# One adaptive hybrid attention layer with four gated branches and output projection

A Trainium2 kernel in Tile, and a series of changes to it. Each change is traced through the code, then its result is given.

The kernel normalises and modulates x, projects it into four attention branches A, B, C and D, gates and merges their outputs, and applies an output projection. The projections in `mm3` run on TensorE with operands split into a float32r high part and a low remainder; ScalarE writes the high part and GpSimd the remainder, from weight pieces that the sync queue loads into two `wst` slots. While `md.on` is set, engine calls are not emitted but recorded by `note`, which derives predecessors from overlapping boxes per tensor name in `hist`. `schedule` then simulates the five engines with modelled times, holds the first touch of each pooled tile until a slot of its tag is free, and `issue` emits the calls in order of simulated start. Semaphores and actual slots are assigned when that emitted stream is built.

## The inputs

The reference program's inputs, by name, type and shape:

~~~text
x: float32 [1, 1024, 1024]
c: float32 [1, 1024]
w_ada: float32 [1, 1024, 3072]
b_ada: float32 [1, 3072]
norm_g: float32 [1, 1024]
w_in: float32 [1, 1024, 3724]
cmp_pos: float32 [1, 2, 32, 64]
cmp_w1: float32 [1, 2, 2048, 64]
cmp_w2: float32 [1, 2, 64, 64]
sink: float32 [1, 4]
w_merge: float32 [1, 4, 1024, 1024]
w_br: float32 [1, 4, 256, 1024]
w_out: float32 [1, 1024, 1024]
final_g: float32 [1024]
~~~

## The kernel

This version passes the check below. Parts that the changes do not touch are left out, as marked.

~~~python
from contextlib import ExitStack
import numpy as np
import concourse.bass as bass
import concourse.tile as tile
from concourse import mybir
from concourse._compat import with_exitstack
F32 = mybir.dt.float32
F32R = mybir.dt.float32r
AF = mybir.ActivationFunctionType
ALU = mybir.AluOpType
PSUM = bass.MemoryType.PSUM
P = 128
S = 1024
D = 1024
NT = S // P
KC = D // P
HD = 64
NH = 4
SLOPES = [2.0 ** (-2 * (h + 1)) for h in range(NH)]
NEG = -1e30
TINY = 1e-30
RMS_EPS = 1e-6
LN_EPS = 1e-5
A_Q, A_KC, A_VC, A_KS, A_VS, A_KW, A_VW, A_G, A_Z = 0, 256, 320, 384, 448, 512, 576, 640, 652
B_Q, B_K, B_V, B_Z = 908, 1164, 1292, 1420
C_Q, C_K, C_V, C_Z = 1676, 1932, 2188, 2444
D_Q, D_K, D_V, D_Z = 2700, 2956, 3212, 3468
NV = 268
KB_ID, KB_DB, KB_ROW, KB_NS, KB_QS, KB_IS, KB_N = 0, 128, 384, 385, 393, 395, 399
KD_DM, KD_XI, KD_ZE, KD_N = 0, 512, 768, 772
KW_N = 672
def shape_constants():
# ... lines 33 to 60 left out
    ks = np.where(d >= 0, -d, NEG).astype(f)
    kw = np.zeros((P, KW_N), f)
    c = np.arange(640)
    d = i[:, None] + 512 - c[None, :]
    kw[:, :640] = np.where((d >= 0) & (d < 512), -d, NEG)
    c = np.arange(32)
    d = i[:, None] - 32 * (c[None, :] - 28) - 31
    kw[:, 640:] = np.where(d >= 0, -d, NEG)
    return kb, km, kd, ks, kw, g_chunk
G_CHUNK = shape_constants()[5]
def chunks(w):
    if w <= 512:
        return [(0, w)]
    if w == 640:
        return [(0, 320), (320, 320)]
    return [(0, 512), (512, w - 512)]
class Op:
    __slots__ = ("eng", "calls", "dur", "lat", "preds", "succs", "tiles", "prio", "start", "step")
    def __init__(self, eng, prio, step):
        self.eng, self.prio, self.step = eng, prio, step
        self.calls, self.dur, self.lat = [], 0.0, 0.0
        self.preds, self.succs, self.tiles = set(), [], []
class Program:
    LATS = {
        "pe": {"pe": 0.0, "act": 197.0, "dve": 197.0, "pool": 224.0, "sp": 200.0},
        "act": {"pe": 281.0, "act": 148.0, "dve": 148.0, "pool": 170.0, "sp": 200.0},
        "dve": {"pe": 256.0, "act": 198.0, "dve": 127.0, "pool": 203.0, "sp": 200.0},
        "pool": {"pe": 280.0, "act": 200.0, "dve": 200.0, "pool": 97.0, "sp": 200.0},
        "sp": {},
    }
    LAT = 200.0
    def __init__(self):
        self.on = False
        self.ops, self.hist, self.tile_of, self.tags = [], {}, {}, {}
        self.step, self.rank = 0, 0
        self.bulk = False
        self.weights = None
    def new_tile(self, ap, tag, bufs):
        t = {"tag": tag, "left": 0, "end": 0.0, "idx": None, "pre": not self.on}
        self.tile_of[ap.tensor.name] = t
        g = self.tags.setdefault(tag, {"bufs": bufs, "tiles": [], "next": 0, "ends": []})
        g["tiles"].append(t)
    @staticmethod
    def box(ap):
        stride, n = ap.ap[0]
        if str(ap.space) == bass.MemoryType.PSUM:
            return ap.tensor.name, 0, 128, 0, 1 << 30
        p0, f0 = divmod(ap.offset, stride)
        lo = hi = f0
        for st, k in ap.ap[1:]:
            if st > 0:
                hi += st * (k - 1)
            else:
                lo += st * (k - 1)
        return ap.tensor.name, p0, p0 + n, lo, hi + 1
    def cost(self, eng, name, out, ins, kw):
        n = 1
        for d in out.shape[1:]:
            n *= d
        psum = any(str(a.space) == bass.MemoryType.PSUM for a in ins + [out])
        cols = sum(1 for a in ins[1:] if a.shape[-1] == 1 and len(a.shape) == 2 and n > 1)
        if eng == "pe":
            m = kw["rhs"] if "rhs" in kw else out
            n = 1
            for d in m.shape[1:]:
                n *= d
            if "rhs" in kw and m.dtype == F32:
                return max(214.0, n * 1.668)
            w = kw["lhsT"] if "rhs" in kw else None
            key = w and (w.tensor.name, w.offset, w.ap)
            same, self.weights = key is not None and key == self.weights, key
            return n * 0.4167 if same else max(107.0, n * 0.4167)
        if eng == "act":
            return (52 if psum else 93) + 0.833 * max(n, ins[0].shape[-1]) + 93 * cols
        if eng == "dve":
            if name == "reciprocal":
                return 69 + 6.25 * n
            if name == "bn_stats":
                return 131.0
            fast = not psum and name in ("tensor_scalar", "tensor_copy")
            return 69 + n * (0.521 if fast else 1.042) + 61 * cols
        if name == "tensor_scalar":
            return 161 + 0.833 * n + 83 * cols
        if name == "memset":
            return 36 + 0.833 * n
        pw = 320.0 if ALU.pow in kw.values() or any(a is ALU.pow for a in self.args) else 0.0
        return 148 + 2.104 * n + pw
    def note(self, eng, name, fn, args, kw):
        self.args = args
        aps = [a for a in list(args) + list(kw.values()) if isinstance(a, bass.AP)]
        out, ins = (aps[0], aps[1:]) if aps else (None, [])
        outs = [out] if aps else []
        if "accum_out" in kw:
            outs.append(kw["accum_out"])
        if name == "tensor_tensor_reduce":
            outs.append(ins[-1])
        last = self.ops[-1] if self.ops else None
        if eng == "pe" and last is not None and last.eng == "pe" and last.step == self.step:
            op = last
        else:
            self.rank += 1
            op = Op(eng, (self.bulk == (eng == "pe"), self.rank), self.step)
            self.ops.append(op)
        i = len(self.ops) - 1
        op.calls.append((fn, args, kw))
        if name == "dma_start":
            n = 4
            for d in out.shape:
                n *= d
            op.dur, op.lat = 60.0, 2300.0 + n / 250.0
        elif aps:
            op.dur += self.cost(eng, name, out, ins, kw)
        else:
            op.dur += 1300.0
        for w, ap in [(False, a) for a in ins] + [(True, a) for a in outs]:
            if str(ap.space) == bass.MemoryType.DRAM:
                continue
            b = self.box(ap)
            h = self.hist.setdefault(b[0], [])
            keep = []
            for j, jw, q0, q1, g0, g1 in h:
                if (w or jw) and q0 < b[2] and b[1] < q1 and g0 < b[4] and b[3] < g1:
                    if j != i:
                        op.preds.add(j)
                    if w and b[1] <= q0 and q1 <= b[2] and b[3] <= g0 and g1 <= b[4]:
                        continue
                keep.append((j, jw, q0, q1, g0, g1))
            keep.append((i, w) + b[1:])
            self.hist[b[0]] = keep
            t = self.tile_of.get(b[0])
            if t is not None and not any(t is y for y in op.tiles):
                op.tiles.append(t)
                t["left"] += 1
                t["idx"] = i
    def run(self, gen):
        for _ in gen or ():
            self.step += 1
        self.step += 1
    def schedule(self):
        import heapq
        ops = self.ops
        for i, op in enumerate(ops):
            for j in op.preds:
                ops[j].succs.append(i)
        for g in self.tags.values():
            live = [t for t in g["tiles"] if t["idx"] is not None]
            pre = [t for t in live if t["pre"]]
            g["free"] = g["bufs"] - len(pre)
            g["q"] = [t for t in live if not t["pre"]]
            g["ends"] = []
        left = [len(op.preds) for op in ops]
        ready = [0.0] * len(ops)
        engs = ("pe", "act", "dve", "pool", "sp")
        free = dict.fromkeys(engs, 0.0)
        fut = {e: [] for e in engs}
        now = {e: [] for e in engs}
        parked = {}
        def gate(i):
            t = 0.0
            new = [x for x in ops[i].tiles if not x["pre"]]
            for x in new:
                g = self.tags[x["tag"]]
                need = sum(1 for y in new if y["tag"] == x["tag"])
                if not any(y is x for y in g["q"][:need]):
                    parked.setdefault(x["tag"], []).append(i)
                    return None
                if g["free"] < need:
                    k = need - max(g["free"], 0)
                    if len(g["ends"]) < k:
                        parked.setdefault(x["tag"], []).append(i)
                        return None
                    t = max(t, sorted(g["ends"])[k - 1] + self.LAT)
            return t
        def offer(i):
            t = gate(i)
            if t is not None:
                heapq.heappush(fut[ops[i].eng], (max(ready[i], t), ops[i].prio, i))
        for i in range(len(ops)):
            if left[i] == 0:
                offer(i)
        done = 0
        order = []
        while done < len(ops):
            best = None
            for e in engs:
                while fut[e] and fut[e][0][0] <= free[e]:
                    _, p, i = heapq.heappop(fut[e])
                    heapq.heappush(now[e], (p, i))
                if now[e]:
                    t = free[e]
                elif fut[e]:
                    t = fut[e][0][0]
                else:
                    continue
                if best is None or t < best[0]:
                    best = (t, e)
            assert best is not None, "no instruction can go on"
            t, e = best
            if not now[e]:
                while fut[e] and fut[e][0][0] <= t:
                    _, p, i = heapq.heappop(fut[e])
                    heapq.heappush(now[e], (p, i))
            _, i = heapq.heappop(now[e])
            op = ops[i]
            new = [x for x in op.tiles if not x["pre"]]
            if new:
                g = gate(i)
                if g is None:
                    continue
                if g > t:
                    heapq.heappush(fut[e], (g, op.prio, i))
                    continue
            op.start = t
            end = t + op.dur
            free[e] = end
            order.append(i)
            done += 1
            touched = set()
            for x in new:
                x["pre"] = True
                g = self.tags[x["tag"]]
                g["q"] = [y for y in g["q"] if y is not x]
                if g["free"] > 0:
                    g["free"] -= 1
                else:
                    g["ends"].remove(min(g["ends"]))
                touched.add(x["tag"])
            for x in op.tiles:
                x["left"] -= 1
                x["end"] = max(x["end"], end + op.lat)
                if x["left"] == 0:
                    self.tags[x["tag"]]["ends"].append(x["end"])
                    touched.add(x["tag"])
            for j in op.succs:
                lat = op.lat or self.LATS[e].get(ops[j].eng, 0.0)
                ready[j] = max(ready[j], end + lat)
                left[j] -= 1
                if left[j] == 0:
                    offer(j)
            for tag in touched:
                for j in parked.pop(tag, []):
                    offer(j)
        order.sort(key=lambda i: (ops[i].start, i))
        return order
    def issue(self):
        names = []
        for i in self.schedule():
            op = self.ops[i]
            for fn, args, kw in op.calls:
                r = fn(*args, **kw)
                names.append((r, op, len(op.calls)))
        self.trace = names
class Engine:
    def __init__(self, prog, eng, which):
        self._p, self._e, self._w = prog, eng, which
    def __getattr__(self, name):
        f, p, w = getattr(self._e, name), self._p, self._w
        def call(*a, **k):
            if not p.on:
                return f(*a, **k)
            p.note(w, name, f, a, k)
        return call
class Pool:
    def __init__(self, prog, pool, bufs):
        self._m, self._p, self._b = prog, pool, bufs
    def tile(self, shape, dt, name, tag=None, bufs=None):
        kw = {} if bufs is None else {"bufs": bufs}
        ap = self._p.tile(shape, dt, name=name, **({} if tag is None else {"tag": tag}), **kw)
        if tag is not None:
            self._m.new_tile(ap, (id(self), tag), bufs or self._b)
        return ap
@with_exitstack
def hybrid_kernel(ctx: ExitStack, tc: tile.TileContext, x, c, w_ada, b_ada, norm_g, w_in, cmp_pos,
                  cmp_w1, cmp_w2, sink, w_merge, w_br, w_out, final_g, kb, km, kd, ks, kw, out):
    nc = tc.nc
    md = Program()
    te, ve, se, po, sy = (Engine(md, e, n) for e, n in ((nc.tensor, "pe"), (nc.vector, "dve"), (nc.scalar, "act"),
                                                        (nc.gpsimd, "pool"), (nc.sync, "sp")))
    def pool(stack, name, bufs, **kw):
        return Pool(md, stack.enter_context(tc.tile_pool(name=name, bufs=bufs, **kw)), bufs)
    cst = ctx.enter_context(tc.tile_pool(name="cst", bufs=1))
    small = pool(ctx, "small", 4)
    wp = pool(ctx, "wp", 2)
    hp = ctx.enter_context(tc.tile_pool(name="hp", bufs=1))
    kbt = cst.tile([P, KB_N], F32, name="kbt")
    ident = kbt[:, KB_ID:KB_ID + P]
    identr = cst.tile([P, P], F32R, name="identr")
    maskr = cst.tile([P, P], F32R, name="maskr")
    mod = cst.tile([P, 24], F32, name="mod")
    silc = cst.tile([P, KC], F32, name="silc")
    sinks = cst.tile([P, NH], F32, name="sinks")
    gates = cst.tile([P, NT, 12], F32, name="gates")
    mhalf = cst.tile([P, 2], F32, name="mhalf")
    kkc = cst.tile([P, 32], F32R, name="kkc")
    llc = cst.tile([P, 32], F32R, name="llc")
    vcr = cst.tile([32, P], F32R, name="vcr")
    post = cst.tile([P, 32], F32, name="post")
    w2t = cst.tile([P, HD], F32, name="w2t")
    hh = hp.tile([P, KC, S], F32R, name="hh")
    hl = hp.tile([P, KC, S], F32R, name="hl")
    w_in_v = w_in[0].rearrange("(k p) c -> p k c", p=P)
    stg = {}
    class Piece:
        def __init__(self, dma, split):
            self.dma, self.split, self.t = dma, split, None
    class Loads:
        def __init__(self):
            self.q, self.nd, self.ns = [], 0, 0
        def dma_upto(self, n):
            while self.nd < min(n, len(self.q)):
                pc = self.q[self.nd]
                pc.t = wp.tile([P, 1024], F32, name=f"wst{self.nd}", tag="wst")
                pc.dma(pc.t)
                self.nd += 1
        def split_upto(self, n):
            while self.ns < n:
                self.dma_upto(self.ns + 1)
                pc = self.q[self.ns]
                pc.split(pc.t)
                self.ns += 1
                self.dma_upto(self.ns + 2)
    st = Loads()
    items = []
    def split_to(hi, lo, src, n):
        se.activation(hi, src, AF.Copy)
        k = hi.shape[1] // 2
        for a in (slice(0, k), slice(k, 2 * k)):
            po.tensor_tensor(lo[:, a], src[:, a], hi[:, a].bitcast(F32), ALU.subtract)
    class Item:
        def __init__(self, cost):
            self.cost, self.gen, self.after = cost, None, None
        def add(self, dma, split):
            st.q.append(Piece(dma, split))
            self.last = len(st.q)
    def add_item(cost):
        it = Item(cost)
        it.idx = len(items)
        items.append(it)
        return it
    def mtile_weights(it, srcs):
        def dma(t):
            o = 0
            v = t[:, :KC * P].rearrange("p (k c) -> p k c", c=P)
            for ap, n in srcs:
                sy.dma_start(v[:, :, o:o + n], ap)
                o += n
        def split(t):
            it.hi = wp.tile([P, KC, P], F32R, name=f"whi{it.idx}", tag="whi")
            it.lo = wp.tile([P, KC, P], F32R, name=f"wlo{it.idx}", tag="wlo")
            split_to(it.hi.rearrange("p k c -> p (k c)"), it.lo.rearrange("p k c -> p (k c)"), t[:, :KC * P], KC * P)
        it.add(dma, split)
    def win(o, n=P):
        return (w_in_v[:, :, o:o + n], n)
    emitted = set()
    def run_items(its):
        for it in its:
            st.split_upto(it.last)
            nxt = items[it.idx + 1] if it.idx + 1 < len(items) else None
            n = 0
            for d in it.gen():
                n += 1
                if n == it.mid and nxt is not None and nxt.gen is not None:
                    st.split_upto(nxt.last)
                yield d
            emitted.add(it)
    def mm3(ps, hi, lo, n0, first=True, last=True):
        sl = slice(n0, n0 + 512)
        for k in range(KC):
            yield [ps, hi, lo] if k == 0 else []
            te.matmul(ps, lhsT=hi[:, k, :], rhs=hh[:, k, sl], start=(k == 0), stop=False)
            te.matmul(ps, lhsT=hi[:, k, :], rhs=hl[:, k, sl], start=False, stop=False)
            te.matmul(ps, lhsT=lo[:, k, :], rhs=hh[:, k, sl], start=False, stop=(k == KC - 1))
    fstack = ctx.enter_context(ExitStack())
    fp = fstack.enter_context(tc.tile_pool(name="fp", bufs=1, side="right"))
    FA = fp.tile([P, 8, S], F32, name="FA")
    ac = ctx.enter_context(ExitStack())
    sp_pool = pool(ac, "sp", 4)
    pools = {"sp": sp_pool}
    def mitem(srcs, evac, done=None):
        it = add_item(10400.0)
        mtile_weights(it, srcs)
        it.mid = 8
        def halves(n):
            ps = pools["d"].tile([P, 512], F32, name=f"d{it.idx}_{n}", tag="d")
            yield from mm3(ps, it.hi, it.lo, n * 512)
            evac(ps, n)
        def gen():
            for n in range(2):
                yield from halves(n)
            if done is not None:
                yield from done()
        it.gen, it.halves = gen, halves
        return it
    def q_item(col, q0, q1, scale):
        def evac(ps, n):
            sl = slice(n * 512, n * 512 + 512)
            s0 = scale if isinstance(scale, float) else scale[0:64]
            s1 = scale if isinstance(scale, float) else scale[64:128]
            se.activation(q0()[0:64, sl], ps[0:64], AF.Copy, scale=s0)
            se.activation(q1()[64:128, sl], ps[64:128], AF.Copy, scale=s1)
            ve.scalar_tensor_tensor(q0()[64:128, sl], ps[0:64], s0, q0()[0:64, sl].bitcast(F32), op0=ALU.mult, op1=ALU.subtract)
            ve.scalar_tensor_tensor(q1()[0:64, sl], ps[64:128], s1, q1()[64:128, sl].bitcast(F32), op0=ALU.mult, op1=ALU.subtract)
        return mitem([win(col)], evac)
    def ck_item(col, kk0, kk1, klo):
        def evac(ps, n):
            sl = slice(n * 512, n * 512 + 512)
            se.activation(kk0()[0:64, sl], ps[0:64], AF.Copy)
            se.activation(kk1()[64:128, sl], ps[64:128], AF.Copy)
            sy.dma_start(kk0()[64:128, sl].bitcast(F32), kk0()[0:64, sl].bitcast(F32))
            sy.dma_start(kk1()[0:64, sl].bitcast(F32), kk1()[64:128, sl].bitcast(F32))
            ve.tensor_tensor(klo()[0:64, sl], ps[0:64], kk0()[0:64, sl].bitcast(F32), ALU.subtract)
            ve.tensor_tensor(klo()[64:128, sl], ps[64:128], kk1()[64:128, sl].bitcast(F32), ALU.subtract)
        return mitem([win(col)], evac)
    def k2_item(srcs, kk0, ll0, kk1, ll1):
        def evac(ps, n):
            sl = slice(n * 512, n * 512 + 512)
            for a, b, kk, ll in ((0, 64, kk0(), ll0()), (64, 0, kk1(), ll1())):
                r, o = slice(a, a + 64), slice(b, b + 64)
                se.activation(kk[r, sl], ps[r], AF.Copy)
                ve.tensor_tensor(ll[r, sl], ps[r], kk[r, sl].bitcast(F32), ALU.subtract)
                sy.dma_start(kk[o, sl].bitcast(F32), kk[r, sl].bitcast(F32))
                sy.dma_start(ll[o, sl].bitcast(F32), ll[r, sl].bitcast(F32))
        return mitem(srcs, evac)
    def v_item(col, vout, tmp, is_d):
        def evac(ps, n):
            se.activation(tmp[:, n * 512:n * 512 + 512], ps, AF.Copy)
        def done():
            for g in range(2):
                ps = pools["d"].tile([P, 512], F32, name=f"vt{col}_{g}", tag="d")
# ... lines 490 to 495 left out
                else:
                    for e in range(2):
                        v = vout()[:, e, 4 * g:4 * g + 4, :]
                        se.activation(v[:, :, 0:64], src[:, :, 64 * e:64 * e + 64], AF.Copy)
                        ve.tensor_tensor(v[:, :, 64:128], src[:, :, 64 * e:64 * e + 64], v[:, :, 0:64].bitcast(F32), ALU.subtract)
        return mitem([win(col)], evac, done)
    def f_item(col, dst, scale):
        def evac(ps, n):
            se.activation(dst[:, n * 512:n * 512 + 512], ps, AF.Copy, scale=scale)
        return mitem([win(col)], evac)
    def z_item(col, y):
        def evac(ps, n):
            t = pools["t1"].tile([P, 512], F32, name=f"z{col}_{n}", tag="t1")
            sl = slice(n * 512, n * 512 + 512)
            se.activation(t, ps, AF.Tanh, scale=0.5)
            ve.scalar_tensor_tensor(t, t, 1.0, ps, op0=ALU.add, op1=ALU.mult)
            po.tensor_tensor(y[:, sl], y[:, sl], t, ALU.mult)
        return mitem([win(col)], evac)
    R = {}
    def rs(i):
        return lambda: R["q"][i] if i in R["q"] else R["m"](i)
    Fs = [FA[:, i, :] for i in range(8)]
    YSLOT = {("C", 0): 0, ("D", 0): 1, ("C", 1): 2, ("D", 1): 3, ("A", 0): 4, ("A", 1): 5, ("B", 0): 7, ("B", 1): 6}
    Y = {k: Fs[v] for k, v in YSLOT.items()}
    CQ = [(0, 1), (7, 8)]
    CK = [(2, 3, 4), (9, 10, 11)]
    CV = [5, 0]
    DQ, DK, DV, DKST, VT = Fs[4], Fs[5], Fs[6], Fs[7], Fs[3]
    DV3 = DV.rearrange("p (t c) -> p t c", c=P)
    AQ = [(0, 1), (6, 11)]
    AK = (2, 3, 4, 5)
    BQ = [(0, 1), (6, 11)]
    BK = (2, 3, 4, 5)
# ... lines 529 to 531 left out
    for p in range(2):
# ... lines 533 to 535 left out
        it_d.append([f_item(D_Q + P * p, DQ, 0.125), f_item(D_K + P * p, DK, 1.0),
                     v_item(D_V + P * p, lambda: DV3, VT, True)])
    it_v = add_item(22000.0)
    it_v.mid = 24
    def vab_piece(k0, k1):
        def dma(t):
            v = t[:, :(k1 - k0) * NV].rearrange("p (k c) -> p k c", c=NV)
            o = 0
            for col, n in ((A_VS, 64), (A_VW, 64), (B_V, 128), (A_G, 12)):
                sy.dma_start(v[:, :, o:o + n], w_in_v[:, k0:k1, col:col + n])
                o += n
        def split(t):
            w = R["w"]
            a, b = k0 * NV, k1 * NV
            split_to(w[:, a:b], w[:, KC * NV + a:KC * NV + b], t[:, :b - a], b - a)
        it_v.add(dma, split)
# ... lines 552 to 554 left out
    def vab_gen():
# ... lines 556 to 559 left out
        for t in range(NT):
            ps = pools["d"].tile([P, 512], F32, name=f"vab{t}", tag="d")
# ... lines 562 to 574 left out
        ve.tensor_scalar(g, g, 1.0, None, op0=ALU.add)
        ve.reciprocal(g, g)
    it_v.gen = vab_gen
    it_aq = [None, None]
    it_aq[0] = q_item(A_Q, rs(AQ[0][0]), rs(AQ[0][1]), qs[0])
    W1S = (4, 5, 7, 4)
    def w1_load(i):
        t = Fs[W1S[i]].rearrange("p (r o) -> p r o", o=P)
        if i < 3:
            po.memset(t[0:64, :, 64:128], 0.0)
            po.memset(t[64:128, :, 0:64], 0.0)
        for j in range(2):
            b = slice(64 * j, 64 * j + 64)
            sy.dma_start(t[b, :, b], cmp_w1[0, j].rearrange("(r d) o -> d r o", d=HD)[:, 8 * i:8 * i + 8, :])
        return t
    def cmp_evac(ps, n):
        if n == 0:
            R["w1"] = [w1_load(i) for i in range(3)]
        ve.tensor_tensor(Fs[6][:, n * 512:n * 512 + 512].rearrange("p (c r) -> p c r", r=32),
                         ps.rearrange("p (c r) -> p c r", r=32),
                         post[:, None, :].to_broadcast([P, 16, 32]), ALU.add)
    def cmp_done():
        zb = Fs[6].rearrange("p (c r) -> p c r", r=32)
        pj = pools["s"].tile([P, 512], F32, name="cj", tag="s")
# ... lines 599 to 605 left out
        sg = small.tile([P, 32], F32, name="sg", tag="sg", bufs=1)
        se.activation(sg, o, AF.Exp, scale=-1.0)
        ve.tensor_scalar(sg, sg, 1.0, None, op0=ALU.add)
        ve.reciprocal(sg, sg)
        ve.tensor_tensor(sg, sg, o, ALU.mult)
        pk = pools["s"].tile([P, 512], F32, name="ckc", tag="s")
        pv = pools["s"].tile([P, 512], F32, name="cvc", tag="s")
        yield [pk, pv, sg]
        te.matmul(pk[0:64, 0:32], lhsT=w2t[0:64], rhs=sg[0:64], start=True, stop=True)
        te.matmul(pv[0:32, 0:64], lhsT=sg[64:128], rhs=w2t[64:128], start=True, stop=True)
        se.activation(kkc[0:64], pk[0:64, 0:32], AF.Copy)
# ... lines 617 to 633 left out
    def gen2(a, b):
        for n in range(2):
            if n == 1:
                yield "H"
            yield from a.halves(n)
            yield from b.halves(n)
# ... lines 640 to 653 left out
    M = {}
    wo_v = w_out[0].rearrange("(k p) c -> p k c", p=P)
    def wo_piece(it, half, j):
        def dma(t):
            sy.dma_start(t[:, :1024].rearrange("p (k c) -> p k c", k=2),
                         wo_v[:, 2 * j:2 * j + 2, half * 512:half * 512 + 512])
        def split(t):
            hi, lo = M["wo"][half]
            g = M["gateb"][:, None, half * 512:half * 512 + 512].to_broadcast([P, 2, 512])
            t3 = t[:, :1024].rearrange("p (k c) -> p k c", k=2)
            ve.tensor_tensor(t3, t3, g, ALU.mult)
            split_to(hi[:, 2 * j:2 * j + 2, :].rearrange("p k c -> p (k c)"),
                     lo[:, 2 * j:2 * j + 2, :].rearrange("p k c -> p (k c)"), t[:, :1024], 1024)
        it.add(dma, split)
    def ada_piece(it, k):
        def dma(t):
            sy.dma_start(t[:, :1024], w_ada[0, k * P:(k + 1) * P, 2 * D:3 * D])
        def split(t):
            g = M["gacc"]
            if k == 0:
                ve.tensor_scalar(g, t[:, :1024], silc[:, 0:1], None, op0=ALU.mult)
            else:
                ve.scalar_tensor_tensor(g, t[:, :1024], silc[:, k:k + 1], g, op0=ALU.mult, op1=ALU.add)
        it.add(dma, split)
    for i, br in enumerate("CDAB"):
# ... lines 679 to 681 left out
        for m in range(8):
# ... lines 683 to 685 left out
            def gen(it=it, i=i, br=br, m=m):
# ... lines 687 to 691 left out
                def out_part(n):
                    sl = slice(n * 512, n * 512 + 512)
                    pq = pools["p"].tile([P, 512], F32, name=f"p{i}_{m}_{n}", tag="p")
# ... lines 695 to 704 left out
                for n in range(2):
                    ps = pools["g"].tile([P, 512], F32, name=f"g{i}_{m}_{n}", tag="g")
                    yield from mm3(ps, it.hi, it.lo, n * 512)
                    ts[n] = M["tp"].tile([P, 512], F32, name=f"mt{i}_{m}_{n}", tag="mt")
# ... lines 709 to 744 left out
    def load_x(t):
        xts[t] = sp_pool.tile([P, S], F32, name=f"xt{t}", tag="sp")
        sy.dma_start(xts[t], x[0, t * P:(t + 1) * P, :])
    def norm_x(t, psum, tag, junk):
        xt = xts.pop(t)
        late = t >= 4
        ss = small.tile([P, 4], F32, name=f"ss{t}", tag="ss", bufs=2)
# ... lines 752 to 761 left out
        for g in range(2):
            tp = psum.tile([P, 512], F32, name=f"xp{t}_{g}", tag=tag)
# ... lines 764 to 784 left out
    with ExitStack() as pc:
        pp = pc.enter_context(tc.tile_pool(name="pp", bufs=1))
        px = pc.enter_context(tc.tile_pool(name="px", bufs=12))
# ... lines 788 to 790 left out
        rows = pp.tile([40, P], F32, name="rows")
# ... lines 792 to 794 left out
        posr = pp.tile([32, P], F32, name="posr")
# ... lines 796 to 803 left out
        tp = ps_x.tile([P, 512], F32, name="tp_rows", tag="xp")
        te.transpose(tp[:, :40], rows, ident[:40, :40])
        cols = pp.tile([P, 40], F32, name="cols")
        ve.tensor_copy(cols, tp[:, :40])
        tp = ps_x.tile([P, 512], F32, name="tp_pos", tag="xp")
# ... lines 809 to 811 left out
        e = pp.tile([P, 8], F32, name="e_c")
# ... lines 813 to 816 left out
        one = pp.tile([P, 1], F32, name="one")
        po.memset(one, 1.0)
        macc = [pp.tile([P, 512], F32, name=f"macc{j}") for j in range(4)]
        pm = ps_x.tile([P, 512], F32, name="pm", tag="pm", bufs=1)
# ... lines 821 to 823 left out
        for j in (0, 2, 1, 3):
            for k in range(KC):
                wt = px.tile([P, 512], F32, name=f"wad{j}_{k}", tag="wad")
# ... lines 827 to 842 left out
    with ac:
        rp = ac.enter_context(tc.tile_pool(name="rp", bufs=1))
# ... lines 845 to 852 left out
        RA = rp.tile([P, 5, S], F32R, name="RA")
        RV = rp.tile([P, 4, S], F32R, name="RV")
        RQ = [rp.tile([P, S], F32R, name=f"RQ{i}") for i in range(1)]
        RW = rp.tile([P, 2, S], F32R, name="RW")
# ... lines 857 to 869 left out
        def uid():
            cnt[0] += 1
            return cnt[0]
        def pv_blocks(y, groups, first, last):
            state = [first]
            def flush(g):
                blocks, hi, lo, fin = g
                for bi, (yc, col, n, nk, v) in enumerate(blocks):
                    f = state[0]
                    state[0] = False
                    te.matmul(y[:, yc:yc + n], lhsT=v, rhs=hi[:nk, col:col + n], start=f, stop=False)
                    te.matmul(y[:, yc:yc + n], lhsT=v, rhs=lo[:nk, col:col + n], start=False,
                              stop=(fin and bi == len(blocks) - 1))
            for gi, group in enumerate(groups):
                t = pools["t"].tile([P, 512], F32, name=f"t{uid()}", tag="t")
# ... lines 885 to 893 left out
                hi = pt_pool.tile([P, 512], F32R, name=f"hi{uid()}", tag="hi")
                lo = pt_pool.tile([P, 512], F32R, name=f"lo{uid()}", tag="lo")
# ... lines 896 to 899 left out
        def y_out(y, dst_cols, e, ycol, n):
            dst, c0 = dst_cols
            r, o = (slice(0, 64), slice(64, 128)) if e == 0 else (slice(64, 128), slice(0, 64))
            tmp = yt_pool.tile([P, 256], F32, name=f"yt{uid()}", tag="yt")
            se.activation(tmp[r, :n], y[o, ycol:ycol + n], AF.Copy)
            ve.tensor_tensor(dst[r, c0:c0 + n], y[r, ycol:ycol + n], tmp[r, :n], ALU.add)
        def c_units(p):
# ... lines 907 to 911 left out
            for e in range(2):
                for m in range(4):
                    def front(res, e=e, m=m):
                        res["a"] = []
                        hr = slice(64 * e, 64 * e + 64)
                        for r in range(2):
# ... lines 918 to 920 left out
                            a = sp_pool.tile([P, S], F32, name=f"ca{uid()}", tag="sp")
                            res["a"].append(a)
                            carry = None
                            for c0, n in reversed(chunks(w)):
                                ps = pools["s"].tile([P, 512], F32, name=f"cs{uid()}", tag="s")
# ... lines 926 to 930 left out
                                l = t1_pool.tile([P, 512], F32, name=f"cl{uid()}", tag="t1")
# ... lines 932 to 939 left out
                                if c0 > 0:
                                    cy = small.tile([P, 1], F32, name=f"cy{uid()}", tag="cy")
# ... lines 942 to 945 left out
                    def back(res, e=e, m=m):
                        a0, a1 = res["a"]
                        y = pools["y"].tile([P, 512], F32, name=f"cy{uid()}", tag="y")
# ... lines 949 to 959 left out
        def d_units(p):
# ... lines 961 to 963 left out
            rbd = small.tile([P, P], F32, name=f"rbd{p}", tag="rbd", bufs=1)
            po.memset(rbd, 0.0)
            units = []
            for n in range(NT):
                bl = slice(n * P, (n + 1) * P)
                def front(res, n=n, bl=bl):
                    sp = [pools["s"].tile([P, 512], F32, name=f"ds{uid()}", tag="s") for _ in range(2)]
# ... lines 971 to 974 left out
                    t = pools["t"].tile([P, 512], F32, name=f"dt{uid()}", tag="t")
                    yield [t]
                    te.transpose(t[:, 0:P], DK[:, bl], ident)
                    w = t1_pool.tile([P, 512], F32, name=f"dw{uid()}", tag="t1")
# ... lines 979 to 983 left out
                def back(res, n=n, bl=bl):
                    w = res["w"]
                    v = DV3[:, n, :]
                    y = pools["y"].tile([P, 512], F32, name=f"dy{uid()}", tag="y")
# ... lines 988 to 993 left out
                    if n < NT - 1:
                        u = pools["s"].tile([P, 512], F32, name=f"du{uid()}", tag="s")
# ... lines 996 to 1000 left out
                    s6 = small.tile([P, 2, 6], F32, name=f"s6{uid()}", tag="s6")
                    mv = small.tile([P, 2, 2], F32, name=f"mv{uid()}", tag="mv")
                    rsd = small.tile([P, 2], F32, name=f"rs{uid()}", tag="rs")
# ... lines 1004 to 1009 left out
                    yt = yt_pool.tile([P, 256], F32, name=f"dyt{uid()}", tag="yt")
# ... lines 1011 to 1013 left out
                    t = pools["t"].tile([P, 512], F32, name=f"dt{uid()}", tag="t")
# ... lines 1015 to 1019 left out
        def a_units(p):
# ... lines 1021 to 1027 left out
            for i in range(NT):
                bl = slice(i * P, (i + 1) * P)
                def score(ps, q, kk, ll):
                    te.matmul(ps, lhsT=q, rhs=kk, start=True, stop=False)
                    te.matmul(ps, lhsT=q, rhs=ll, start=False, stop=True)
                def softmax(segs, mx, n):
                    ve.tensor_tensor(mx[:, 0:n], mx[:, 0:n], ns[:, 0:n], ALU.mult)
                    den = small.tile([P, 4], F32, name=f"den{uid()}", tag="den")
# ... lines 1036 to 1044 left out
                def front1(res, i=i, bl=bl):
                    w = (i + 1) * P
                    mx = small.tile([P, 8], F32, name=f"mx{uid()}", tag="mx")
                    segs = []
                    for e in range(2):
                        sps = sp_pool.tile([P, S], F32, name=f"as{uid()}", tag="sp")
                        init = -3e38
                        for c0, n in chunks(w):
                            ps = pools["s"].tile([P, 512], F32, name=f"ap{uid()}", tag="s")
# ... lines 1054 to 1064 left out
                def back1(res, i=i, bl=bl):
                    y = pools["y"].tile([P, 512], F32, name=f"ay{uid()}", tag="y")
                    ytile[i] = y
                    blocks = [(0, [res["p"][e][:, b * P:(b + 1) * P] for e in range(2)], P, v4[:, 0, b, :]) for b in range(i + 1)]
                    yield from pv_blocks(y, [blocks[j:j + 2] for j in range(0, len(blocks), 2)], True, False)
                def front2(res, i=i, bl=bl):
# ... lines 1071 to 1074 left out
                    mx = small.tile([P, 8], F32, name=f"mx{uid()}", tag="mx")
                    segw, segc = [], []
                    for e in range(2):
                        q = qq[e][:, bl]
                        sps = sp_pool.tile([P, S], F32, name=f"aw{uid()}", tag="sp")
                        n = chunks(w)[0][1]
                        ps = pools["s"].tile([P, 512], F32, name=f"ap{uid()}", tag="s")
# ... lines 1082 to 1085 left out
                        ps = pools["s"].tile([P, 512], F32, name=f"ap{uid()}", tag="s")
# ... lines 1087 to 1114 left out
        def b_units(p):
# ... lines 1116 to 1121 left out
            for i in range(NT):
# ... lines 1123 to 1126 left out
                def front(res, i=i, bl=bl, w=w, k0=k0):
                    mx = small.tile([P, 8], F32, name=f"mx{uid()}", tag="mx")
                    den = small.tile([P, 4], F32, name=f"den{uid()}", tag="den")
                    sps = sp_pool.tile([P, S], F32, name=f"bs{uid()}", tag="sp").rearrange("p (e c) -> p e c", e=2)
                    ps = pools["s"].tile([P, 512], F32, name=f"bp{uid()}", tag="s")
# ... lines 1132 to 1150 left out
                def back(res, i=i, nb=nb):
                    y = pools["y"].tile([P, 512], F32, name=f"by{uid()}", tag="y")
                    blocks = [(0, [res["s"][:, e, b * P:(b + 1) * P] for e in range(2)], P, v[:, i - nb + 1 + b, :]) for b in range(nb)]
                    yield from pv_blocks(y, [blocks], True, True)
                    for e in range(2):
                        y_out(y, (Y["B", p], i * P), e, e * P, P)
                units.append((front, back))
            return units
        def h_units():
            def front(t):
                def f(res):
                    yield from norm_x(t, pools["s"], "s", lambda g: t1_pool.tile([P, 512], F32, name=f"xq{t}_{g}", tag="t1"))
                    if t == 7:
                        finish_h(1)
                        sy.dma_start(DKST[:, :KD_N], kd)
                return f
            return [(front(t), lambda res: iter(())) for t in range(4, 8)]
        def lns(units):
            se.preload_act_table_set("natural_log_exp_and_others")
            return units
# ... lines 1171 to 1211 left out
    acc = astack.enter_context(tc.tile_pool(name="accp", bufs=1)).tile([P, 8, S], F32, name="acc")
    M["acc"] = acc
    with ExitStack() as mc:
        mp = mc.enter_context(tc.tile_pool(name="mp", bufs=1))
        M["tp"] = mc.enter_context(tc.tile_pool(name="mtp", bufs=4))
        pwp = mc.enter_context(tc.tile_pool(name="pwp", bufs=2))
        pools["g"] = mc.enter_context(tc.tile_pool(name="ps_g", bufs=3, space=PSUM))
        pools["p"] = mc.enter_context(tc.tile_pool(name="ps_p", bufs=3, space=PSUM))
        yh = mp.tile([P, 2, S], F32R, name="yh")
        yl = mp.tile([P, 2, S], F32R, name="yl")
        M["yh"], M["yl"], M["pw"] = yh, yl, {}
        def ysplit(br):
            for k in range(2):
                src = Y[br, k]
                for n in range(2):
                    sl = slice(n * 512, n * 512 + 512)
                    se.activation(yh[:, k, sl], src[:, sl], AF.Copy, scale=0.25)
                    ve.scalar_tensor_tensor(yl[:, k, sl], src[:, sl], 0.25, yh[:, k, sl].bitcast(F32),
                                            op0=ALU.mult, op1=ALU.subtract)
        M["ysplit"] = ysplit
        pst = {}
        def pw_dma(j):
            if j < 32:
                i, m = divmod(j, 8)
                bi = "ABCD".index("CDAB"[i])
                t = pwp.tile([P, 2, P], F32, name=f"pst{j}", tag="pst")
                sy.dma_start(t, w_br[0, bi].rearrange("(k p) c -> p k c", p=P)[:, :, m * P:(m + 1) * P])
                pst[j] = t
        def pwprep(j):
            if j < 32:
                t = pst.pop(j)
                hi = pwp.tile([P, 2, P], F32R, name=f"phi{j}", tag="phi")
                lo = pwp.tile([P, 2, P], F32R, name=f"plo{j}", tag="plo")
                se.activation(hi, t, AF.Copy)
                po.tensor_tensor(lo, t, hi.bitcast(F32), ALU.subtract)
                M["pw"][divmod(j, 8)] = (hi, lo)
                pw_dma(j + 2)
# ... lines 1249 to 1257 left out
        wop = ctx.enter_context(tc.tile_pool(name="wop", bufs=1, side="right"))
        M["wo"] = [[wop.tile([P, KC, 512], F32R, name=f"wo0{v}") for v in "hl"]]
        gateb = M["gateb"] = wop.tile([P, D], F32, name="gateb")
        M["gacc"] = wop.tile([P, D], F32, name="gacc")
        ones = mp.tile([P, P], F32, name="ones")
        po.memset(ones, 1.0)
        sy.dma_start(gateb, b_ada[0, 2 * D:3 * D].partition_broadcast(P))
        for _ in g:
            if it_m[26] in emitted and not M.get("gate"):
                M["gate"] = True
                for v in range(2):
                    gs = slice(v * 512, v * 512 + 512)
                    ps = pools["p"].tile([P, 512], F32, name=f"pg{v}", tag="p")
# ... lines 1271 to 1278 left out
    op = ctx.enter_context(tc.tile_pool(name="op", bufs=1))
    ox = ctx.enter_context(tc.tile_pool(name="ox", bufs=3))
    ps_o = ctx.enter_context(tc.tile_pool(name="ps_o", bufs=6, space=PSUM))
    M["wo"].append([op.tile([P, KC, 512], F32R, name=f"wo1{v}") for v in "hl"])
    res = op.tile([P, NT, 512], F32, name="res")
    fgb = M["gacc"]
    ssq = op.tile([P, 8 * NT], F32, name="ssq")
    for ch in range(2):
        whi, wlo = M["wo"][ch]
        for t in range(NT):
# ... lines 1289 to 1291 left out
            xt = ox.tile([P, 512], F32, name=f"ox{ch}_{t}", tag="ox")
            sy.dma_start(xt, x[0, tl, ch * 512:ch * 512 + 512])
            o = res[:, t, :] if ch == 0 else ox.tile([P, 512], F32, name=f"oo{t}", tag="oo")
            sq = ox.tile([P, 512], F32, name=f"osq{ch}_{t}", tag="osq", bufs=1)
# ... lines 1296 to 1298 left out
            for j, cs in enumerate(parts):
                ps = ps_o.tile([P, 512], F32, name=f"po{ch}_{t}_{j}", tag="o")
# ... lines 1301 to 1316 left out
_INS = ["x", "c", "w_ada", "b_ada", "norm_g", "w_in", "cmp_pos", "cmp_w1", "cmp_w2", "sink", "w_merge", "w_br", "w_out", "final_g"]
_OUTS = [((1, 1024, 1024), "float32")]
def kernel(**inputs):
# ... lines 1320 to 1327 left out
    for name in _INS + list(consts):
        a = _np.ascontiguousarray(consts[name] if name in consts else inputs[name])
        arrays[f"in_{name}_dram"] = a
        args.append(nc.dram_tensor(f"in_{name}_dram", a.shape, _mybir.dt.from_np(a.dtype), kind="ExternalInput").ap())
    for i, (shape, dtype) in enumerate(_OUTS):
        dt = _mybir.dt.from_np(_np.dtype(dtype))
        args.append(nc.dram_tensor(f"out_{i}_dram", shape, dt, kind="ExternalOutput").ap())
# ... lines 1335 to 1340 left out
~~~

## The check

Each version is built for the chip and then run in the instruction-level simulator with its race detector on. The run must end, and the outputs must be finite and agree with the reference within bounds. A version can fail by a data race (a PSUM bank conflict among them), a semaphore race, a deadlock, NaN or inf, wrong values, a read of memory that it has not written, or a refusal by the build. The simulator fills memory that was never written with NaN and refuses most reads of bytes that still belong to an earlier tile. Tile gives a tile its slot at its first write; tiles of one tag take their slots in the order in which the code first writes them, while other ready work may be reordered; a deadlock over slots is found when the kernel is built.

## Change 1, to the kernel above

~~~diff
--- before.py
+++ after.py
@@ -81,20 +81,12 @@
         self.calls, self.dur, self.lat = [], 0.0, 0.0
         self.preds, self.succs, self.tiles = set(), [], []
 class Program:
-    LATS = {
-        "pe": {"pe": 0.0, "act": 197.0, "dve": 197.0, "pool": 224.0, "sp": 200.0},
-        "act": {"pe": 281.0, "act": 148.0, "dve": 148.0, "pool": 170.0, "sp": 200.0},
-        "dve": {"pe": 256.0, "act": 198.0, "dve": 127.0, "pool": 203.0, "sp": 200.0},
-        "pool": {"pe": 280.0, "act": 200.0, "dve": 200.0, "pool": 97.0, "sp": 200.0},
-        "sp": {},
-    }
-    LAT = 200.0
+    LAT = 180.0
     def __init__(self):
         self.on = False
         self.ops, self.hist, self.tile_of, self.tags = [], {}, {}, {}
         self.step, self.rank = 0, 0
         self.bulk = False
-        self.weights = None
     def new_tile(self, ap, tag, bufs):
         t = {"tag": tag, "left": 0, "end": 0.0, "idx": None, "pre": not self.on}
         self.tile_of[ap.tensor.name] = t
@@ -118,7 +110,6 @@
         for d in out.shape[1:]:
             n *= d
         psum = any(str(a.space) == bass.MemoryType.PSUM for a in ins + [out])
-        cols = sum(1 for a in ins[1:] if a.shape[-1] == 1 and len(a.shape) == 2 and n > 1)
         if eng == "pe":
             m = kw["rhs"] if "rhs" in kw else out
             n = 1
@@ -126,27 +117,16 @@
                 n *= d
             if "rhs" in kw and m.dtype == F32:
                 return max(214.0, n * 1.668)
-            w = kw["lhsT"] if "rhs" in kw else None
-            key = w and (w.tensor.name, w.offset, w.ap)
-            same, self.weights = key is not None and key == self.weights, key
-            return n * 0.4167 if same else max(107.0, n * 0.4167)
+            return max(107.0, n * 0.4167)
         if eng == "act":
-            return (52 if psum else 93) + 0.833 * max(n, ins[0].shape[-1]) + 93 * cols
+            return (52 if psum else 93) + 0.833 * max(n, ins[0].shape[-1] if ins else 0)
         if eng == "dve":
-            if name == "reciprocal":
-                return 69 + 6.25 * n
-            if name == "bn_stats":
-                return 131.0
             fast = not psum and name in ("tensor_scalar", "tensor_copy")
-            return 69 + n * (0.521 if fast else 1.042) + 61 * cols
-        if name == "tensor_scalar":
-            return 161 + 0.833 * n + 83 * cols
-        if name == "memset":
-            return 36 + 0.833 * n
-        pw = 320.0 if ALU.pow in kw.values() or any(a is ALU.pow for a in self.args) else 0.0
-        return 148 + 2.104 * n + pw
+            return 70 + n * (0.6 if fast else 1.04)
+        if eng == "pool":
+            return 70 + 1.2 * n if name == "tensor_scalar" else 100 + 2.25 * n
+        return 60.0
     def note(self, eng, name, fn, args, kw):
-        self.args = args
         aps = [a for a in list(args) + list(kw.values()) if isinstance(a, bass.AP)]
         out, ins = (aps[0], aps[1:]) if aps else (None, [])
         outs = [out] if aps else []
@@ -164,10 +144,7 @@
         i = len(self.ops) - 1
         op.calls.append((fn, args, kw))
         if name == "dma_start":
-            n = 4
-            for d in out.shape:
-                n *= d
-            op.dur, op.lat = 60.0, 2300.0 + n / 250.0
+            op.dur, op.lat = 60.0, 2500.0
         elif aps:
             op.dur += self.cost(eng, name, out, ins, kw)
         else:
@@ -292,7 +269,7 @@
                     self.tags[x["tag"]]["ends"].append(x["end"])
                     touched.add(x["tag"])
             for j in op.succs:
-                lat = op.lat or self.LATS[e].get(ops[j].eng, 0.0)
+                lat = op.lat if op.lat else (0.0 if ops[j].eng == e else self.LAT)
                 ready[j] = max(ready[j], end + lat)
                 left[j] -= 1
                 if left[j] == 0:
~~~

The change replaces the scheduler's cost tables with a simpler model: one cross-engine latency `LAT` of 180, zero latency on the same engine, a fixed DMA latency, and coarser durations per engine. Two things are to be checked: whether the order from `schedule` still respects every recorded dependency and slot gate under the new times, and whether no remaining code needs `LATS`, `weights` or `args`.

`schedule` starts an operation no earlier than `max(ready[i], t)`, and `ready[j]` is at least a predecessor's end plus latency. Each modelled duration is positive: at least 52 on ScalarE, 70 on VectorE and GpSimd, 107 on TensorE, 60 for a DMA, 1300 without operands. So even with latency 0.0 a successor starts strictly later, and the sort by `(ops[i].start, i)` keeps it behind.

A first touch takes an unused slot or consumes one entry of `g["ends"]`, at least `LAT` = 180 after that tile's last operation ended. Counted by their recorded operations, at most `bufs` tiles of a tag are therefore live anywhere in the issued order. `gate` returns `None` only on queue position or a count of finished tiles. Once an operation's new tiles stand at the head of their queues, no other tile can take those slots, so a gate that would pass keeps passing and which operations get through does not depend on durations.

`LATS` was read in the `op.succs` loop, `weights` in the TensorE branch, `args` for `pw`; the diff rewrites all three. `LAT` remains for `gate`, and `if ins else 0` covers a ScalarE call without input.

Verdict: it passes the check.

Result: the version passed the check.

## Change 2, to the kernel above

~~~diff
--- before.py
+++ after.py
@@ -187,11 +187,6 @@
                 keep.append((j, jw, q0, q1, g0, g1))
             keep.append((i, w) + b[1:])
             self.hist[b[0]] = keep
-            t = self.tile_of.get(b[0])
-            if t is not None and not any(t is y for y in op.tiles):
-                op.tiles.append(t)
-                t["left"] += 1
-                t["idx"] = i
     def run(self, gen):
         for _ in gen or ():
             self.step += 1
~~~

The change removes from `note` the lines that record which pool tiles an operation touches, so `op.tiles` stays empty and `t["idx"]` stays `None`. Two things are to be checked: whether the order from `schedule` first writes tiles of each tag in an order in which slots can be freed, and whether `gate` and the tag bookkeeping stay consistent with no tile recorded.

With those lines gone `op.tiles` is empty, so `gate` returns 0.0 and only predecessors and engines hold an operation. `po.memset(rbd, 0.0)` writes a fresh tile and reads nothing, so the memset for the second pair is ready at 0.0. At 36 + 0.833 × 128 = 143 each, both `rbd` memsets fit on Pool before any recorded `po.tensor_tensor` of `split_to`, which for a `mtile_weights` piece follows an activation of 93 + 0.833 × 1024 = 946 plus 170.

`rbd` has `bufs=1`. The second memset waits in Pool's stream for the first tile, which serves the D units of pair 0. Those read `DK`, made by matmuls whose `lo` operand Pool subtracts. `md.issue()` runs inside `tc.manual_schedule()`, so the subtractions stand behind the memset. The two held `wst` tiles await theirs as well, so the next weight DMA finds 0 of 2 slots. The memset waits for `DK`, and `DK` for the memset.

The bookkeeping itself agrees with itself: `live` and `g["q"]` are empty, `g["free"]` stays at `bufs`, and nothing consults them.

Verdict: it deadlocks.

Result: the version deadlocked.

~~~text
DeadlockException: Deadlock detected!
Tile rbd1_850 (needed by I-1776, InstMemset from kernel.py::305) is waiting for a slot of tag 'rbd' of pool 'small' (bufs=1); all of that tag's slots are held by rbd0_580.
Tile wst3_380 (needed by I-1772, InstDMACopy from kernel.py::305) is waiting for a slot of tag 'wst' of pool 'wp' (bufs=2); all of that tag's slots are held by wst0_332, wst1_334.
If the tiles on a line above must be live at the same time, raise bufs= for their tag or give some of them another tag.
  line 1330, in kernel: with _tile.TileContext(nc) as tc:
~~~

## Change 3, to the kernel above

~~~diff
--- before.py
+++ after.py
@@ -212,94 +212,28 @@
         ready = [0.0] * len(ops)
         engs = ("pe", "act", "dve", "pool", "sp")
         free = dict.fromkeys(engs, 0.0)
-        fut = {e: [] for e in engs}
+        later = {e: [] for e in engs}
         now = {e: [] for e in engs}
-        parked = {}
-        def gate(i):
-            t = 0.0
-            new = [x for x in ops[i].tiles if not x["pre"]]
-            for x in new:
-                g = self.tags[x["tag"]]
-                need = sum(1 for y in new if y["tag"] == x["tag"])
-                if not any(y is x for y in g["q"][:need]):
-                    parked.setdefault(x["tag"], []).append(i)
-                    return None
-                if g["free"] < need:
-                    k = need - max(g["free"], 0)
-                    if len(g["ends"]) < k:
-                        parked.setdefault(x["tag"], []).append(i)
-                        return None
-                    t = max(t, sorted(g["ends"])[k - 1] + self.LAT)
-            return t
-        def offer(i):
-            t = gate(i)
-            if t is not None:
-                heapq.heappush(fut[ops[i].eng], (max(ready[i], t), ops[i].prio, i))
         for i in range(len(ops)):
             if left[i] == 0:
-                offer(i)
-        done = 0
+                heapq.heappush(later[ops[i].eng], (0.0, i))
         order = []
-        while done < len(ops):
-            best = None
-            for e in engs:
-                while fut[e] and fut[e][0][0] <= free[e]:
-                    _, p, i = heapq.heappop(fut[e])
-                    heapq.heappush(now[e], (p, i))
-                if now[e]:
-                    t = free[e]
-                elif fut[e]:
-                    t = fut[e][0][0]
-                else:
-                    continue
-                if best is None or t < best[0]:
-                    best = (t, e)
-            assert best is not None, "no instruction can go on"
-            t, e = best
-            if not now[e]:
-                while fut[e] and fut[e][0][0] <= t:
-                    _, p, i = heapq.heappop(fut[e])
-                    heapq.heappush(now[e], (p, i))
-            _, i = heapq.heappop(now[e])
+        while len(order) < len(ops):
+            t, e = min((max(free[e], 0.0 if now[e] else later[e][0][0]), e) for e in engs if now[e] or later[e])
+            while later[e] and later[e][0][0] <= t:
+                i = heapq.heappop(later[e])[1]
+                heapq.heappush(now[e], (ops[i].prio, i))
+            i = heapq.heappop(now[e])[1]
             op = ops[i]
-            new = [x for x in op.tiles if not x["pre"]]
-            if new:
-                g = gate(i)
-                if g is None:
-                    continue
-                if g > t:
-                    heapq.heappush(fut[e], (g, op.prio, i))
-                    continue
             op.start = t
-            end = t + op.dur
-            free[e] = end
+            free[e] = t + op.dur
             order.append(i)
-            done += 1
-            touched = set()
-            for x in new:
-                x["pre"] = True
-                g = self.tags[x["tag"]]
-                g["q"] = [y for y in g["q"] if y is not x]
-                if g["free"] > 0:
-                    g["free"] -= 1
-                else:
-                    g["ends"].remove(min(g["ends"]))
-                touched.add(x["tag"])
-            for x in op.tiles:
-                x["left"] -= 1
-                x["end"] = max(x["end"], end + op.lat)
-                if x["left"] == 0:
-                    self.tags[x["tag"]]["ends"].append(x["end"])
-                    touched.add(x["tag"])
             for j in op.succs:
                 lat = op.lat or self.LATS[e].get(ops[j].eng, 0.0)
-                ready[j] = max(ready[j], end + lat)
+                ready[j] = max(ready[j], free[e] + lat)
                 left[j] -= 1
                 if left[j] == 0:
-                    offer(j)
-            for tag in touched:
-                for j in parked.pop(tag, []):
-                    offer(j)
+                    heapq.heappush(later[ops[j].eng], (ready[j], j))
         order.sort(key=lambda i: (ops[i].start, i))
         return order
     def issue(self):
~~~

The change rewrites `schedule` as a list scheduler driven by dependencies, engine availability and priority, removing `gate`, `parked` and the slot accounting in its loop. Two things are to be checked: whether the `later` and `now` heaps yield every operation once and after its predecessors, and whether the resulting order of first writes and last uses lets every tile of a tag obtain a slot.

An operation enters `later` once, when `left` is 0, with its ready time as key. It moves to `now` once that time is at most t, and t is never below `free[e]`. Each operation therefore comes out once, after its predecessors.

Slots no longer appear anywhere in that choice. `pc.dma` writes a fresh `wst` tile from DRAM, and `po.memset(rbd, 0.0)` has no input, so both kinds are ready at 0.0. A memset lasts 36 + 0.833 × 128 = 143 on Pool. A recorded subtraction of `split_to` for a `mtile_weights` piece comes at 946 + 170 or later, behind its activation. The second pair's memset is thus issued on Pool ahead of the subtractions.

It needs the one `rbd` slot, held by the tile of pair 0 until that pair's D units are done. They read `DK`, whose projection needs a weight piece and Pool's `lo` remainder. Pool runs in order and stands at the memset, so no remainder is made. Both `wst` slots stay held by unsplit pieces, and the next weight DMA waits too. Neither `rbd` nor `wst` can free a slot.

Verdict: it deadlocks.

Result: the version deadlocked.

~~~text
DeadlockException: Deadlock detected!
Tile rbd1_850 (needed by I-1776, InstMemset from kernel.py::244) is waiting for a slot of tag 'rbd' of pool 'small' (bufs=1); all of that tag's slots are held by rbd0_580.
Tile wst3_380 (needed by I-1772, InstDMACopy from kernel.py::244) is waiting for a slot of tag 'wst' of pool 'wp' (bufs=2); all of that tag's slots are held by wst0_332, wst1_334.
If the tiles on a line above must be live at the same time, raise bufs= for their tag or give some of them another tag.
  line 1269, in kernel: with _tile.TileContext(nc) as tc:
~~~

## Change 4, on top of change 1

~~~diff
--- before.py
+++ after.py
@@ -144,7 +144,10 @@
         i = len(self.ops) - 1
         op.calls.append((fn, args, kw))
         if name == "dma_start":
-            op.dur, op.lat = 60.0, 2500.0
+            n = 4
+            for d in out.shape:
+                n *= d
+            op.dur, op.lat = 60.0, 2300.0 + n / 250.0
         elif aps:
             op.dur += self.cost(eng, name, out, ins, kw)
         else:
@@ -164,11 +167,6 @@
                 keep.append((j, jw, q0, q1, g0, g1))
             keep.append((i, w) + b[1:])
             self.hist[b[0]] = keep
-            t = self.tile_of.get(b[0])
-            if t is not None and not any(t is y for y in op.tiles):
-                op.tiles.append(t)
-                t["left"] += 1
-                t["idx"] = i
     def run(self, gen):
         for _ in gen or ():
             self.step += 1
~~~

The change makes the modelled DMA latency depend on transfer size and removes the recording of tiles touched by each operation in `note`. Two things are to be checked: whether `op.lat` computed from `out.shape` affects only the modelled times and is defined for every DMA, and whether first writes to tiles of one tag are issued in an order that slot releases can satisfy.

`out` is the first access pattern of a DMA, so `n` is defined; a `[P, KC, P]` weight load gives 524288 bytes and a latency of 2300 + 2097 = 4397. It enters only `ready[j]`, since the tile ends that also used it are no longer kept.

With no tile recorded, `new` is empty and `gate` returns 0.0. The `rbd` memset has no input and a fresh output, hence no predecessor. Under this cost model it takes 100 + 2.25 × 128 = 388, so the second pair's memset can start on Pool at 388. A recorded subtraction for a `mtile_weights` piece needs its activation first, 946 + 180 = 1126. Weight DMAs into fresh `wst` tiles are ready at 0.0 as well.

In issued order the second memset asks for the only `rbd` slot while pair 0's tile holds it for its D units. Those units need `DK`, and `DK` needs `it.lo` from `po.tensor_tensor`, which stands behind that memset on the in-order Pool stream. The pieces in the 2 `wst` slots await subtractions behind that memset too, so the following weight DMA cannot start. The circle is closed.

Verdict: it deadlocks.

Result: the version deadlocked.

~~~text
DeadlockException: Deadlock detected!
Tile rbd1_850 (needed by I-1781, InstMemset from kernel.py::285) is waiting for a slot of tag 'rbd' of pool 'small' (bufs=1); all of that tag's slots are held by rbd0_580.
Tile wst3_380 (needed by I-1772, InstDMACopy from kernel.py::285) is waiting for a slot of tag 'wst' of pool 'wp' (bufs=2); all of that tag's slots are held by wst0_332, wst1_334.
If the tiles on a line above must be live at the same time, raise bufs= for their tag or give some of them another tag.
  line 1310, in kernel: with _tile.TileContext(nc) as tc:
~~~
